# AdaLN second-gate weight streaming through the idle half of a gather buffer, and a single DRAM tile for the expert weight table

A Trainium2 kernel in Tile, reviewed for correctness before it was run.

## The reference

~~~python
import math
import jax
import jax.numpy as jnp
from jax import lax
import numpy as np
D_MODEL = 2048
BATCH = 1
SEQ = 256
DEPTH = 1
GRID_W = 64
CTX_LEN = 256
EPS = 1e-6
GMLP_GROUPS = 8
GMLP_CH = D_MODEL // 2 // GMLP_GROUPS
D_A = GMLP_GROUPS * GMLP_CH
CHUNK = 128
DIFF_HEADS = 8
DIFF_QK = D_MODEL // 4 // DIFF_HEADS
DIFF_V = 2 * DIFF_QK
D_QK = DIFF_HEADS * 2 * DIFF_QK
D_V = DIFF_HEADS * DIFF_V
ROPE_BASE = 10000.0
Q_BLOCK = 128
D_MIX = D_A + D_V
D_IN = 2 * D_A + 2 * D_QK + D_V
PEER_HEADS = 8
N_KEYS = 128
N_EXPERTS = N_KEYS * N_KEYS
PEER_DK = 256
PEER_TOPK = 16
PEER_BLOCK = 128
kernel_name = 'hybrid_gmlp_diffattn_peer_dit_block'
def rms_norm(x, g):
    xf = x.astype(jnp.float32)
    y = xf * lax.rsqrt(jnp.mean(xf * xf, axis=-1, keepdims=True) + EPS)
    return (y * g.astype(jnp.float32)).astype(x.dtype)
def group_layer_norm(v, g):
    B, L, _ = v.shape
    vf = v.astype(jnp.float32).reshape(B, L, GMLP_GROUPS, GMLP_CH)
    mu = jnp.mean(vf, axis=-1, keepdims=True)
    d = vf - mu
    y = d * lax.rsqrt(jnp.mean(d * d, axis=-1, keepdims=True) + EPS)
    return (y.reshape(B, L, D_A) * g.astype(jnp.float32)).astype(v.dtype)
def modulate(h, shift, scale):
    return h * (1 + scale) + shift
def adaln(cond, w, b):
    mod = jax.nn.silu(cond) @ w + b
    return [m[:, None, :] for m in jnp.split(mod, 6, axis=-1)]
def axial_rope(t):
    n_tok = t.shape[1]
    n_rows = n_tok // GRID_W
    rows = jnp.repeat(jnp.arange(n_rows, dtype=jnp.float32), GRID_W)
    cols = jnp.tile(jnp.arange(GRID_W, dtype=jnp.float32), n_rows)
    n_freq = DIFF_QK // 4
    inv = ROPE_BASE ** (-jnp.arange(n_freq, dtype=jnp.float32) / n_freq)
    ang = jnp.concatenate([rows[:, None] * inv, cols[:, None] * inv], axis=-1)
    cos = jnp.cos(ang)[None, :, None, None, :]
    sin = jnp.sin(ang)[None, :, None, None, :]
    te = t[..., 0::2].astype(jnp.float32)
    to = t[..., 1::2].astype(jnp.float32)
    out = jnp.stack([te * cos - to * sin, te * sin + to * cos], axis=-1)
    return out.reshape(t.shape).astype(t.dtype)
def qk_heads(z, g):
    B, L, _ = z.shape
    return rms_norm(z.reshape(B, L, DIFF_HEADS, 2, DIFF_QK), g)
def mixer_inputs(h, w_in, q_g, k_g, use_rope):
    B, L, _ = h.shape
    z = h @ w_in
    u_a, v_a, q, k, v = jnp.split(z, [D_A, 2 * D_A, 2 * D_A + D_QK, 2 * D_A + 2 * D_QK], axis=-1)
    q = qk_heads(q, q_g)
    k = qk_heads(k, k_g)
    if use_rope:
        q = axial_rope(q)
        k = axial_rope(k)
    return u_a, v_a, q, k, v.reshape(B, L, DIFF_HEADS, DIFF_V)
def context_kv(hc, w_in, k_g):
    B, L, _ = hc.shape
    z = hc @ w_in[:, 2 * D_A + D_QK:]
    k, v = jnp.split(z, [D_QK], axis=-1)
    return qk_heads(k, k_g), v.reshape(B, L, DIFF_HEADS, DIFF_V)
def chunk_gmlp(u, v, ln_g, ws, bs):
    B, L, _ = u.shape
    u = jax.nn.gelu(u, approximate=False)
    v = group_layer_norm(jax.nn.gelu(v, approximate=False), ln_g)
    vc = v.reshape(B, L // CHUNK, CHUNK, GMLP_GROUPS, GMLP_CH)
    mixed = jnp.einsum('gpq,bnqgc->bnpgc', ws, vc) + bs.T[None, None, :, :, None]
    return u * mixed.reshape(B, L, D_A)
def diff_lambda(lq1, lk1, lq2, lk2, lam_init):
    f32 = jnp.float32
    return (jnp.exp(jnp.sum(lq1.astype(f32) * lk1.astype(f32)))
            - jnp.exp(jnp.sum(lq2.astype(f32) * lk2.astype(f32))) + lam_init)
def diff_attention(q, k, v, lam):
    B, Lq = q.shape[0], q.shape[1]
    n_blk = Lq // Q_BLOCK
    qb = jnp.moveaxis(q.reshape(B, n_blk, Q_BLOCK, DIFF_HEADS, 2, DIFF_QK), 1, 0)
    scale = DIFF_QK ** -0.5
    def block(q_blk):
        s = jnp.einsum('bqhcd,bkhcd->bhcqk', q_blk, k).astype(jnp.float32) * scale
        p = jax.nn.softmax(s, axis=-1)
        a = p[:, :, 0] - lam * p[:, :, 1]
        return jnp.einsum('bhqk,bkhd->bqhd', a.astype(v.dtype), v)
    out = lax.map(block, qb)
    return jnp.moveaxis(out, 0, 1).reshape(B, Lq, DIFF_HEADS, DIFF_V)
def merge_mixers(a_out, attn, subln_g, lam_init, w_out):
    B, L = a_out.shape[0], a_out.shape[1]
    attn = rms_norm(attn, subln_g) * (1.0 - lam_init)
    return jnp.concatenate([a_out, attn.reshape(B, L, D_V)], axis=-1) @ w_out
def peer_ffn(h, wq, keys, u_tab, v_tab):
    B, L, D = h.shape
    hb = h.reshape(B * L // PEER_BLOCK, PEER_BLOCK, D)
    def block(ht):
        q = (ht @ wq).reshape(PEER_BLOCK, PEER_HEADS, 2, PEER_DK // 2)
        s = jnp.einsum('thcd,hcnd->thcn', q, keys).astype(jnp.float32)
        s_a, i_a = lax.top_k(s[:, :, 0], PEER_TOPK)
        s_b, i_b = lax.top_k(s[:, :, 1], PEER_TOPK)
        cand_s = (s_a[..., :, None] + s_b[..., None, :]).reshape(PEER_BLOCK, PEER_HEADS, PEER_TOPK * PEER_TOPK)
        cand_i = (i_a[..., :, None] * N_KEYS + i_b[..., None, :]).reshape(PEER_BLOCK, PEER_HEADS, PEER_TOPK * PEER_TOPK)
        top_s, pos = lax.top_k(cand_s, PEER_TOPK)
        idx = jnp.take_along_axis(cand_i, pos, axis=-1)
        gate = jax.nn.softmax(top_s, axis=-1)
        u_e = jnp.take(u_tab, idx, axis=0)
        act = jax.nn.gelu(jnp.einsum('thkd,td->thk', u_e, ht).astype(jnp.float32), approximate=False)
        v_e = jnp.take(v_tab, idx, axis=0)
        return jnp.einsum('thk,thkd->td', (gate * act).astype(v_tab.dtype), v_e)
    return lax.map(block, hb).reshape(B, L, D)
def setup_inputs(seed: int = 0) -> dict:
    key = jax.random.key(seed)
    ks = jax.random.split(key, 26)
    f32 = jnp.float32
    def nrm(k, shape, scale):
        return jax.random.normal(k, shape, f32) * scale
    D = D_MODEL
    return {
        'x': nrm(ks[0], (BATCH, SEQ, D), 1.0),
        'c': nrm(ks[1], (BATCH, D), 1.0),
        'ctx': nrm(ks[2], (BATCH, CTX_LEN, D), 1.0),
        'c_ctx': nrm(ks[3], (D,), 1.0),
        'w_ada': nrm(ks[4], (DEPTH, D, 6 * D), D ** -0.5),
        'b_ada': nrm(ks[5], (DEPTH, 6 * D), 0.02),
        'norm1_g': 1.0 + nrm(ks[6], (DEPTH, D), 0.05),
        'norm2_g': 1.0 + nrm(ks[7], (DEPTH, D), 0.05),
        'w_in': nrm(ks[8], (DEPTH, D, D_IN), D ** -0.5),
        'gmlp_ln_g': 1.0 + nrm(ks[9], (DEPTH, D_A), 0.05),
        'gmlp_ws': nrm(ks[10], (DEPTH, GMLP_GROUPS, CHUNK, CHUNK), 0.5 * CHUNK ** -0.5),
        'gmlp_bs': 1.0 + nrm(ks[11], (DEPTH, GMLP_GROUPS, CHUNK), 0.1),
        'q_norm_g': 1.0 + nrm(ks[12], (DEPTH, DIFF_QK), 0.05),
        'k_norm_g': 1.0 + nrm(ks[13], (DEPTH, DIFF_QK), 0.05),
        'lambda_q1': nrm(ks[14], (DEPTH, DIFF_QK), 0.1),
        'lambda_k1': nrm(ks[15], (DEPTH, DIFF_QK), 0.1),
        'lambda_q2': nrm(ks[16], (DEPTH, DIFF_QK), 0.1),
        'lambda_k2': nrm(ks[17], (DEPTH, DIFF_QK), 0.1),
        'subln_g': 1.0 + nrm(ks[18], (DEPTH, DIFF_V), 0.05),
        'w_out': nrm(ks[19], (DEPTH, D_MIX, D), D_MIX ** -0.5),
        'peer_wq': nrm(ks[20], (DEPTH, D, PEER_HEADS * PEER_DK), D ** -0.5),
        'peer_keys': nrm(ks[21], (DEPTH, PEER_HEADS, 2, N_KEYS, PEER_DK // 2), (PEER_DK // 2) ** -0.5),
        'peer_u': nrm(ks[22], (DEPTH, N_EXPERTS, D), D ** -0.5),
        'peer_v': nrm(ks[23], (DEPTH, N_EXPERTS, D), 0.5),
    }
def reference(x, c, ctx, c_ctx, w_ada, b_ada, norm1_g, norm2_g, w_in, gmlp_ln_g, gmlp_ws, gmlp_bs,
              q_norm_g, k_norm_g, lambda_q1, lambda_k1, lambda_q2, lambda_k2, subln_g, w_out,
              peer_wq, peer_keys, peer_u, peer_v):
    for l in range(DEPTH):
        lam_init = 0.8 - 0.6 * math.exp(-0.3 * l)
        lam = diff_lambda(lambda_q1[l], lambda_k1[l], lambda_q2[l], lambda_k2[l], lam_init)
        sh1, sc1, g1, sh2, sc2, g2 = adaln(c, w_ada[l], b_ada[l])
        mods_c = adaln(c_ctx[None, :], w_ada[l], b_ada[l])
        hc = modulate(rms_norm(ctx, norm1_g[l]), mods_c[0], mods_c[1])
        if l < DEPTH - 1:
            u_c, va_c, q_c, k_c, v_c = mixer_inputs(hc, w_in[l], q_norm_g[l], k_norm_g[l], False)
        else:
            k_c, v_c = context_kv(hc, w_in[l], k_norm_g[l])
        h = modulate(rms_norm(x, norm1_g[l]), sh1, sc1)
        u_a, v_a, q, k, v = mixer_inputs(h, w_in[l], q_norm_g[l], k_norm_g[l], True)
        a_out = chunk_gmlp(u_a, v_a, gmlp_ln_g[l], gmlp_ws[l], gmlp_bs[l])
        attn = diff_attention(q, jnp.concatenate([k_c, k], axis=1), jnp.concatenate([v_c, v], axis=1), lam)
        x_new = x + g1 * merge_mixers(a_out, attn, subln_g[l], lam_init, w_out[l])
        h2 = modulate(rms_norm(x_new, norm2_g[l]), sh2, sc2)
        x_new = x_new + g2 * peer_ffn(h2, peer_wq[l], peer_keys[l], peer_u[l], peer_v[l])
        if l < DEPTH - 1:
            a_c = chunk_gmlp(u_c, va_c, gmlp_ln_g[l], gmlp_ws[l], gmlp_bs[l])
            attn_c = diff_attention(q_c, k_c, v_c, lam)
            ctx = ctx + mods_c[2] * merge_mixers(a_c, attn_c, subln_g[l], lam_init, w_out[l])
            hc2 = modulate(rms_norm(ctx, norm2_g[l]), mods_c[3], mods_c[4])
            ctx = ctx + mods_c[5] * peer_ffn(hc2, peer_wq[l], peer_keys[l], peer_u[l], peer_v[l])
        x = x_new
    return x
_drawn_inputs = setup_inputs
def setup_inputs(seed=0):
    import zlib
    import numpy as np
    out = dict(_drawn_inputs(seed))
    spreads = {}
    factors = {'gmlp_ln_g': 3.135, 'q_norm_g': 3.893, 'k_norm_g': 3.839, 'lambda_q1': 7.591}
    for name, (base, spread) in spreads.items():
        noise = np.random.default_rng([zlib.crc32(name.encode()), seed]).standard_normal(out[name].shape)
        drawn = base * np.exp(spread * noise) if base else spread * noise
        out[name] = jnp.asarray(drawn.astype(out[name].dtype))
    for name, factor in factors.items():
        out[name] = (out[name] * factor).astype(out[name].dtype)
    return out
~~~

## The kernel before

This version passed the check below.

Parts that the change does not touch are left out, as marked.

~~~python
from contextlib import ExitStack
import numpy as np
import concourse.bass as bass
import concourse.tile as tile
from concourse import mybir
from concourse.masks import make_identity
from concourse._compat import with_exitstack
F32 = mybir.dt.float32
F32R = mybir.dt.float32r
U32 = mybir.dt.uint32
BF = mybir.dt.bfloat16
AF = mybir.ActivationFunctionType
ALU = mybir.AluOpType
AX = mybir.AxisListType
PSUM = bass.MemoryType.PSUM
DRAM = bass.MemoryType.DRAM
P = 128
D = 2048
KT = D // P
T = 256
TT = T // P
H = 8
DQ = 64
EPS = 1e-6
LAM0 = 0.2
NE = 128
TOPK = 16
NEG = -3.0e38
NG = 8
LAG = 32
TB = 16
TD = 192
GT = 64
HP = 400
UX = 8
RA = 3
NSPL = 3
NRAW = 5
AP_ = (4,)
WU = True
UJ = [0, 2, 4, 5, 7, 8, 9, 11, 12, 13, 14, 15]
UE = 5
DL = 1
RQ = 'y'
ANCH = 1
LEAD = 3
RL = 6
PIECES = [[0, 4], [4, 4], [8, 2], [10, 2], [12, 2], [14, 2]]
FK = [2, 0, 2, 1]
FV = [2, 2, 3, 2]
NF = [[1, 1], [1, 2], [1, 1], [1, 2], [1, 1], [1, 2], [1, 0], [1, 2], [1, 1], [1, 2], [1, 1], [1, 2], [1, 1], [1, 2], [1, 1], [2, 2], [0, 0], [0, 0]]
# ... lines 52 to 54 left out
HV = [7, 9, 14, 15]
UP = 1
HB = [1, 1, 2, 2, 2, 2, 2, 2, 2]
WP = 2
WO = False
SEGS = ((0, 1, 16, 0), (1, 3, 8, 16), (4, 4, 4, 40), (8, 8, 1, 56))
NC = 64
@with_exitstack
def dit_block(ctx: ExitStack, tc: tile.TileContext, xT, ctxT, cT, wad1, wada, bada, n1g, n2g,
              wkvq, wu, lng, wsT, gbs, qg, kg, lams, slg, rope, ctab, wout, wq, keysT, ut, vt, b5, utab, vtab, out):
    nc = tc.nc
    mm = nc.tensor.matmul
    V, S, G = nc.vector, nc.scalar, nc.gpsimd
    const = ctx.enter_context(tc.tile_pool(name="const", bufs=1))
    bigp = ctx.enter_context(tc.tile_pool(name="bigp", bufs=6))
    rawp = ctx.enter_context(tc.tile_pool(name="rawp", bufs=NRAW))
    splp = ctx.enter_context(tc.tile_pool(name="splp", bufs=NSPL))
    small = ctx.enter_context(tc.tile_pool(name="small", bufs=8))
    psz = ctx.enter_context(tc.tile_pool(name="psz", bufs=4, space=PSUM))
    psm = ctx.enter_context(tc.tile_pool(name="psm", bufs=2, space=PSUM))
    psn = ctx.enter_context(tc.tile_pool(name="psn", bufs=2, space=PSUM))
    dram = ctx.enter_context(tc.tile_pool(name="dram", bufs=T // TB, space=DRAM))
    phase = ExitStack()
    work = phase.enter_context(tc.tile_pool(name="work_a", bufs=1))
    def big(shape, dt=F32):
        return bigp.tile(shape, dt, tag="big", name="big")
    def w2(shape, dt=F32):
        return work.tile(shape, dt, tag="w2", name="w2", bufs=W2)
    def w1(shape=(P, T), dt=F32):
        return work.tile(list(shape), dt, tag="w1", name="w1", bufs=4)
    def s8(shape=(P, 8)):
        return small.tile(list(shape), F32, tag="s8", name="s8")
    def s1():
        return small.tile([P, 1], F32, tag="s1", name="s1")
    def z512():
        return psz.tile([P, 512], F32, tag="z", name="z")
    def m512():
        return psm.tile([P, 512], F32, tag="m", name="m")
    def n512():
        return psn.tile([P, 512], F32, tag="n", name="n")
    W2 = 7
    def load(src):
        r = rawp.tile([P, 1024], F32, tag="raw", name="raw")
# ... lines 98 to 100 left out
    def split(src, raw=None):
        raw = raw or load(src)
        hi = splp.tile([P, 1024], F32R, tag="hi", name="hi")
        lo = splp.tile([P, 1024], F32R, tag="lo", name="lo")
# ... lines 105 to 108 left out
    def mm3(ps, ah, al, bh, bl, first, last):
        mm(ps, ah, bh, start=first, stop=False)
        mm(ps, ah, bl, start=False, stop=False)
        mm(ps, al, bh, start=False, stop=last)
    def mm2(ps, wh, wl, act, first, last, n=T):
        mm(ps[:, :2 * n], wh, act[:, :, :n], start=first, stop=last)
        mm(ps[:, :n], wl, act[:, 0, :n], start=False, stop=last, skip_group_check=True)
    def fold(ps, dst, n=T):
        t = w1([P, n])
        S.copy(t, ps[:, n:2 * n])
        V.tensor_tensor(dst, ps[:, :n], t, op=ALU.add)
    ct = const.tile([P, KT, 2], F32, name="ct")
    nc.scalar.dma_start(ct, cT)
    xs, ctxs = big([P, KT, T]), big([P, KT, T])
    for src, dst in ((xT, xs), (ctxT, ctxs)):
        for i in range(2):
            nc.sync.dma_start(dst[:, 8 * i:8 * i + 8, :], src[:, 8 * i:8 * i + 8, :])
    ident = const.tile([P, P], F32, name="ident")
    make_identity(nc, ident)
    ones_d = const.tile([P, P], F32, name="ones_d")
    G.memset(ones_d, 1.0 / D)
    ones_1 = const.tile([P, P], F32, name="ones_1")
    G.memset(ones_1, 1.0)
    iota = const.tile([P, P], F32, name="iota")
    G.iota(iota, pattern=[[1, P]], base=0, channel_multiplier=0, allow_small_or_imprecise_dtypes=True)
    eps = const.tile([P, 1], F32, name="eps")
    G.memset(eps, EPS)
    cs = const.tile([P, KT, 32], F32, name="cs")
    G.memset(cs, 0.0)
    S.activation(cs[:, :, 0:2], ct, AF.Silu)
    ba = const.tile([P, 6, KT], F32, name="ba")
    nc.scalar.dma_start(ba, bada)
    g1n = const.tile([P, KT], F32, name="g1n")
    nc.scalar.dma_start(g1n, n1g)
    g2n = const.tile([P, KT], F32, name="g2n")
    nc.scalar.dma_start(g2n, n2g)
    lg_sb = const.tile([P, 8], F32, name="lg_sb")
    nc.scalar.dma_start(lg_sb, lng)
    sl_sb = const.tile([P, 1], F32, name="sl_sb")
    nc.scalar.dma_start(sl_sb, slg)
    tabs = const.tile([P, 32], F32, name="tabs")
    nc.scalar.dma_start(tabs, ctab.to_broadcast([P, 32]))
    mods = const.tile([P, 3, KT], F32, name="mods")
    def rms_scale(src, ones):
        ps = m512()
        acc = w2([P, 2, T])
        S.activation(acc, src[:, 0:2, :], AF.Square)
        for k2 in range(1, KT // 2):
            sq = w2([P, 2, T])
            S.activation(sq, src[:, 2 * k2:2 * k2 + 2, :], AF.Square)
            V.tensor_tensor(acc, acc, sq, op=ALU.add)
        yield
        for i in range(2):
            mm(ps[:, :T], ones, acc[:, i, :], start=(i == 0), stop=(i == 1))
        rb = rms_recip(ps)
        for k4 in range(4):
            v = src[:, 4 * k4:4 * k4 + 4, :]
            V.tensor_tensor(v, v, rb[:, None, :].to_broadcast([P, 4, T]), op=ALU.mult)
    def rms_recip(ps):
        sd = w1()
        S.activation(sd, ps[:, :T], AF.Sqrt, bias=eps)
        rb = w1()
        V.reciprocal(rb, sd)
        return rb
    def row_cols(sb, dst, m):
        tp = m512()
        for q in range(4):
            nc.tensor.transpose(tp[:, q * P:(q + 1) * P], sb[:, q * P:(q + 1) * P], ident)
        tv = tp.rearrange("p (q j r) -> p q j r", q=4, r=32)
        V.tensor_tensor(dst.rearrange("p (j q) -> p q j", q=4), tv[:, :, :, 0],
                        ba[:, m, :].rearrange("p (j q) -> p q j", q=4), op=ALU.add)
    def mod_row(acc, m):
        sb = w2([P, 512])
        V.tensor_copy(sb, acc)
        row_cols(sb, mods[:, m - 2, :], m)
    c1 = const.tile([P, KT], F32, name="c1")
    mq = const.tile([P, KT, 2, 2], F32, name="mq")
    gs1 = const.tile([P, KT, 2], F32, name="gs1")
    lmm = [None]
    def adaln_part(k0, n):
        acc = n512()
        w = n * P
        nk = 4 // n
        last = KT // nk - 1
        for i in range(last + 1):
            src = wad1[4 * k0 + i]
            if i % RA == 1:
                r = work.tile([P, 1024], F32, tag="ra", name="ra", bufs=2)
                nc.sync.dma_start(r, src)
            else:
                r = load(src)
            for kk in range(nk):
                k = i * nk + kk
                for m in range(2):
                    g = 32 * (2 * (k % 2) + m)
                    c = (2 * kk + m) * w
                    lmm[0] = mm(acc[g:g + 32, :w], cs[:, k, :], r[:, c:c + w], start=(k < 2), stop=(k >= KT - 2))
            yield
        sb = w2([P, w])
        V.tensor_copy(sb, acc[:, :w])
        tp = m512()
        for q in range(n):
            nc.tensor.transpose(tp[:, q * P:(q + 1) * P], sb[:, q * P:(q + 1) * P], ident)
        tv = tp[:, :w].rearrange("p (q g r) -> p q g r", q=n, r=32)
        ks = slice(k0, k0 + n)
        V.tensor_tensor(mq[:, ks], tv[:, :, 0:2, 0:2],
                        ba[:, 0:2, ks].rearrange("p m q -> p q m")[:, :, :, None].to_broadcast([P, n, 2, 2]), op=ALU.add)
        V.tensor_tensor(mq[:, ks], tv[:, :, 2:4, 0:2], mq[:, ks], op=ALU.add)
        V.scalar_tensor_tensor(gs1[:, ks, :], mq[:, ks, 1, :], 1.0, g1n[:, ks, None].to_broadcast([P, n, 2]),
                               op0=ALU.add, op1=ALU.mult)
    def adaln_g2():
        acc = z512()
        for k in range(KT):
            for i in range(2):
                r = load(wada[3, k, i])
                for jj in range(2):
                    g = 32 * (2 * i + jj)
                    mm(acc[g:g + 32, :], cs[:, k, :], r[:, jj * 512:(jj + 1) * 512], start=(k == 0),
                       stop=(k == KT - 1))
                yield
        S.copy(g2s, acc)
    def adaln_dve(m):
        acc = work.tile([P, D], F32, tag="ada", name="ada", bufs=1)
        for k in range(KT):
            for i in range(2):
                r = work.tile([P, 1024], F32, tag="ra", name="ra", bufs=2)
                {'g': G, 's': S, 'y': nc.sync}[RQ].dma_start(r, wada[m - 2, k, i])
                a = acc[:, i * 1024:(i + 1) * 1024]
                if k == 0:
                    V.tensor_scalar(a, r, c1[:, k:k + 1], None, op0=ALU.mult)
                else:
                    V.scalar_tensor_tensor(a, r, c1[:, k:k + 1], a, op0=ALU.mult, op1=ALU.add)
            yield
        ps = m512()
        for j in range(4):
            mm(ps[32 * j:32 * j + 32, :], ones_1[:, 0:32], acc[:, j * 512:(j + 1) * 512], start=True, stop=True)
        mod_row(ps, m)
    def adaln_pe(m):
        acc = n512()
        for k in range(KT):
            for i in range(2):
                r = work.tile([P, 1024], F32, tag="ra", name="ra", bufs=2)
                {'g': G, 's': S, 'y': nc.sync}[RQ].dma_start(r, wada[m - 2, k, i])
                for jj in range(2):
                    g = 32 * (2 * i + jj)
                    mm(acc[g:g + 32, :], cs[:, k, :], r[:, jj * 512:(jj + 1) * 512], start=(k == 0),
                       stop=(k == KT - 1))
            yield
        mod_row(acc, m)
    rms = [rms_scale(v, ones_d) for v in (xs, ctxs)]
    for r in rms:
        next(r)
    gq_sb = work.tile([P, DQ], F32, name="gq_sb")
    nc.scalar.dma_start(gq_sb, qg.to_broadcast([P, DQ]))
    gk_sb = work.tile([P, DQ], F32, name="gk_sb")
    nc.scalar.dma_start(gk_sb, kg.to_broadcast([P, DQ]))
    lm_sb = w2([P, 4, DQ])
    nc.scalar.dma_start(lm_sb, lams.to_broadcast([P, 4 * DQ]).rearrange("p (a d) -> p a d", d=DQ))
    rp = work.tile([P, TT, 2, 32], F32, name="rp")
    nc.scalar.dma_start(rp, rope)
    rtab = {}
    for nm, g in (("q", gq_sb), ("k", gk_sb)):
        for i in range(2):
            tb = work.tile([P, TT, 2, 32], F32, name=f"tb{nm}{i}")
            for t in range(TT):
                V.tensor_tensor(tb[:, t], g.rearrange("p (a d) -> p a d", a=2),
                                rp[:, t, i:i + 1, :].to_broadcast([P, 2, 32]), op=ALU.mult)
            rtab[nm, i] = tb
    lsum = const.tile([P, 2], F32, name="lsum")
    ljunk = w2([P, 2, DQ])
    V.tensor_tensor(ljunk, lm_sb.rearrange("p (a b) d -> p a b d", b=2)[:, :, 0, :],
                    lm_sb.rearrange("p (a b) d -> p a b d", b=2)[:, :, 1, :], op=ALU.mult)
    V.tensor_reduce(lsum, ljunk, axis=AX.X, op=ALU.add)
    sl8 = const.tile([P, 1], F32, name="sl8")
    V.tensor_scalar(sl8, sl_sb, 1.0 - LAM0, None, op0=ALU.mult)
    def hsplit(v, hs, k0, n):
        o = hs[k0 // 8][:, k0 % 8:k0 % 8 + n]
        S.copy(o[:, :, 0, :], v)
        return V.tensor_sub(o[:, :, 1, :], v, o[:, :, 0, :])
    hc = [big([P, 8, 2, T], F32R) for _ in range(2)]
    hx = [big([P, 8, 2, T], F32R) for _ in range(2)]
    def make_h(k0, n):
        for src, r, dst in ((ctxs, 1, hc), (xs, 0, hx)):
            for k2 in range(k0, k0 + n, 2):
                o = dst[k2 // 8][:, k2 % 8:k2 % 8 + 2]
                for i in range(2):
                    k = k2 + i
                    S.activation(o[:, i, 0, :], src[:, k, :], AF.Identity, scale=gs1[:, k, r:r + 1],
                                 bias=mq[:, k, 0, r:r + 1])
                    V.tensor_scalar(src[:, k, :], src[:, k, :], gs1[:, k, r:r + 1], mq[:, k, 0, r:r + 1],
# ... lines 299 to 301 left out
    def chain(ms, f):
        for m in ms:
            yield from f(m)
    ada = {3: chain((2, 3, 4)[:3 - len(AP_)], adaln_dve), 4: chain(AP_, adaln_pe)}
    def fill(m, n=1):
# ... lines 307 to 316 left out
    def tok_steps(c, k2, tl, ps, raw=None):
        hi, lo = split(wkvq[c, k2 // 2, k2 % 2], raw)
        for kk in range(2):
            k = 2 * k2 + kk
            wh, wl = hi[:, kk * 512:(kk + 1) * 512], lo[:, kk * 512:(kk + 1) * 512]
            for t in tl:
                hs, tt = toks[t]
                h = hs[k // 8][:, k % 8, :, tt * P:(tt + 1) * P]
                mm3(ps[t], h[:, 0, :], h[:, 1, :], wh, wl, k == 0, k == KT - 1)
                yield
    def tok_part(*a):
        for _ in tok_steps(*a):
# ... lines 329 to 366 left out
    vtok = work.tile([P, 4, 1024], F32, name="vtok")
# ... lines 368 to 377 left out
    for i, (k0, n) in enumerate(PIECES):
# ... lines 379 to 382 left out
        else:
            with tc.issue_after(ins.ins):
                V.tensor_copy(c1, cs[:, :, 0])
        na = 4 * PIECES[i + 1][1] if i + 1 < len(PIECES) else 0
        done = 0
        st = 0
        for k2 in range(k0 // 2, (k0 + n) // 2):
            for c, tl, ps in ((0, (0, 1, 2, 3), pk), (4, (2, 3), pq)):
                for _ in tok_steps(c, k2, tl, ps):
                    while done < LEAD + na * st // (6 * n):
                        next(nxt, None)
                        done += 1
                    st += 1
        for _ in nxt:
            pass
# ... lines 398 to 418 left out
    lexp = const.tile([P, 2], F32, name="lexp")
    S.activation(lexp, lsum, AF.Exp)
    nlam = const.tile([P, 1], F32, name="nlam")
# ... lines 422 to 424 left out
    ssq = const.tile([P, TT, H], F32, name="ssq")
    def att_scores(h, t):
        pr, zz = [], []
        for c in range(2):
            sp = z512()
            mm(sp, qTt[c * DQ:(c + 1) * DQ, h, t * P:(t + 1) * P], kTt[c * DQ:(c + 1) * DQ, h, :],
               start=True, stop=True)
            mx = s1()
# ... lines 433 to 439 left out
            V.reciprocal(rz, zt)
            pr.append(p)
            zz.append(rz)
        V.tensor_tensor(zz[1], zz[1], nlam, op=ALU.mult)
        S.activation(pr[1], pr[1], AF.Copy, scale=zz[1])
# ... lines 445 to 453 left out
    def att_out(h, t, aT):
        op = m512()
        for kc in range(4):
            mm(op[:, :P], aT[:, kc, :], vtok[:, kc, h * P:(h + 1) * P], start=(kc == 0), stop=(kc == 3))
        V.tensor_copy(obt[:, t, h * P:(h + 1) * P], op[:, :P])
        junk = w1([P, P])
# ... lines 460 to 489 left out
    def gmlp_mix(t):
        vv = va[:, t].rearrange("p (g c) -> p g c", c=P)
        for g4 in range(2):
            ps = m512()
            for gi in range(4):
                g = 4 * g4 + gi
                mm(ps[:, gi * P:(gi + 1) * P], vv[:, g, :], ws_sb[:, g, :], start=True, stop=True)
            for gi in range(4):
                g = 4 * g4 + gi
                V.scalar_tensor_tensor(vv[:, g, :], ps[:, gi * P:(gi + 1) * P], lg_sb[:, g:g + 1],
                                       bs_sb[:, g, :], op0=ALU.mult, op1=ALU.add)
    def fillers():
        for c in (5, 6, 7):
            ps = {t: z512() for t in (2, 3)}
            for k2 in range(8):
                tok_part(c, k2, (2, 3), ps)
                if k2 < 7:
                    yield
            for t in (2, 3):
                if c == 5:
                    qk_post(ps[t], t, "q", qTt, 4, t - 2)
                else:
                    (V.tensor_copy if t % 2 else S.copy)(va[:, t - 2, (c - 6) * 512:(c - 5) * 512], ps[t])
            yield
        for j in range(8):
            ps = z512()
            for half in range(2):
# ... lines 517 to 527 left out
                if j == 4 and half == 0:
                    for t in range(TT):
                        gmlp_mix(t)
                yield
    fl = fillers()
    def run_f(n):
# ... lines 534 to 564 left out
    for hp in range(H // 2):
# ... lines 566 to 572 left out
        V.scalar_tensor_tensor(hl, tv, sl8, hh, op0=ALU.mult, op1=ALU.subtract)
    xn = big([P, KT, T])
    for i in range(2):
        nc.scalar.dma_start(xn[:, 8 * i:8 * i + 8, :], xT[:, 8 * i:8 * i + 8, :])
    rms2 = n512()
    sqa = work.tile([P, T], F32, name="sqa")
    drain(4)
    gs2 = const.tile([P, KT], F32, name="gs2")
    V.scalar_tensor_tensor(gs2, mods[:, 2, :], 1.0, g2n, op0=ALU.add, op1=ALU.mult)
    xg = [big([P, 8, 2, T + 2], F32R) for _ in range(2)]
    for g in range(4):
        ps = {}
        for kh in range(2):
            for jp in (2 * g, 2 * g + 1):
                for i in range(2):
# ... lines 588 to 593 left out
                    if kh == 1:
# ... lines 595 to 601 left out
                        S.activation(sq, xn[:, j, :], AF.Square)
                        if 0 < j < KT - 1:
                            V.tensor_tensor(sqa, sqa, sq, op=ALU.add)
                        o = xg[j // 8][:, j % 8]
                        S.activation(o[:, 0, :T], xn[:, j, :], AF.Copy, scale=gs2[:, j:j + 1])
                        V.scalar_tensor_tensor(o[:, 1, :T], xn[:, j, :], gs2[:, j:j + 1], o[:, 0, :T],
                                               op0=ALU.mult, op1=ALU.subtract)
    mm(rms2[:, :T], ones_d, sqa, start=True, stop=False)
    drain(3)
    for kh in range(2):
# ... lines 612 to 622 left out
    q_first(0, 0)
    mm(rms2[:, :T], ones_d, sq, start=False, stop=True)
    r2 = rms_recip(rms2)
    q_first(0, 1)
    xd = dram.tile([P, TT, D], F32, tag="xd", name="xd", bufs=1)
    def xn_rows(b):
# ... lines 629 to 633 left out
        xr = work.tile([P, TT, T], F32, tag="ob", name="xr", bufs=3)
        S.copy(xr, tp.rearrange("p (t d) -> p t d", t=TT))
        nc.scalar.dma_start(xd[:, :, b * T:(b + 1) * T], xr)
    h2 = [big([P, 8, 2, T], F32R) for _ in range(2)]
    gb0 = big([P, 2, D])
    hrow = gb0[:, 0]
    k0 = 0
    for n in HB:
# ... lines 642 to 652 left out
        td = w1([P, n, 2, GT])
        S.copy(td, t[:, :, None, TD:].to_broadcast([P, n, 2, GT]))
        for i in range(n):
            k = k0 + i
# ... lines 657 to 663 left out
    for j in range(WP):
# ... lines 665 to 669 left out
        qp = const.tile([P, T], F32, name=f"qp{j}")
        V.tensor_tensor(qp, wps[j][:, :T], r2, op=ALU.mult)
        V.tensor_scalar(qp, qp, qb, None, op0=ALU.add)
        wqp.append(qp)
    phase.close()
    gep = ctx.enter_context(tc.tile_pool(name="gep", bufs=LAG // NG + 1))
    wtp = ctx.enter_context(tc.tile_pool(name="wtp", bufs=1))
    late = ctx.enter_context(tc.tile_pool(name="late", bufs=1))
    seld = late.tile([P, 2, GT], F32, name="seld")
    fold64 = late.tile([P, GT], F32, name="fold64")
    for i in range(2):
        V.tensor_copy(seld[:, i, :], ident[:, GT:])
    V.tensor_tensor(fold64, ident[:, :GT], ident[:, GT:], op=ALU.add)
    g2s = cs.rearrange("p k c -> p (k c)")
    iu = late.tile([P, GT], U32, name="iu")
    gate = late.tile([P, GT], F32, name="gate")
    dots = late.tile([P, GT], F32, name="dots")
    work = phase.enter_context(tc.tile_pool(name="work_b", bufs=1))
    W2 = 1
    keys = big([P, 16, NE])
    nc.scalar.dma_start(keys, keysT)
    tk = big([P, 4096])
# ... lines 692 to 721 left out
    def scores(j, qp):
        sp = m512()
        for t in range(TT):
            mm(sp[:, t * P:(t + 1) * P], qp[:, t * P:(t + 1) * P], keys[:, j, :], start=True, stop=True)
        ss = w1()
        S.copy(ss, sp[:, :T])
# ... lines 728 to 739 left out
    def lookup(h0, nh):
# ... lines 741 to 757 left out
        def oht():
            return work.tile([P, ns, 16], BF, tag="oh", name="oh", bufs=4)
# ... lines 760 to 779 left out
            V.tensor_tensor(jf[:, t], pf[:, t], jf[:, t], op=ALU.subtract)
            V.tensor_reduce(dst[:, 0], ga, axis=AX.X, op=ALU.add)
            eq = oht()
            V.tensor_tensor(eq, flat(jf[:, t])[:, :, None].to_broadcast([P, ns, 16]),
                            iota[:, None, 0:16].to_broadcast([P, ns, 16]), op=ALU.is_equal)
            for h in range(nh):
                r = slice(h * TOPK, (h + 1) * TOPK)
                G.tensor_tensor(eq[:, r], eq[:, r], tkfv[:, t, h0 + h, 1, None, :].to_broadcast([P, TOPK, 16]),
                                op=ALU.mult)
            V.tensor_reduce(dst[:, 1], eq, axis=AX.X, op=ALU.add)
    gel = {}
    def gel_tile(a):
        if a % NG == 0:
            gel[a // NG] = gep.tile([P, NG, TD], F32, tag="ge", name="ge")
        return gel[a // NG][:, a % NG, :]
    def u_bank(a):
        return (m512 if a % 2 and a >= len(UJ) else n512)()
    def u_tile(a):
        if a >= NE:
            return
        ps = u_bank(a)
        feat_chunk(ut[a], h2, ps, True, TD)
        fold(ps, gel_tile(a), TD)
    u_next = 0
    def rows_of(h0):
        ps = m512()
        mm(ps[:, :96], seld.rearrange("p a b -> p (a b)"), expi[:, :, 1, h0 * TOPK:(h0 + 2) * TOPK],
           start=True, stop=True)
        sv = late.tile([P, 3, 2, TOPK], F32, tag="sv", name="sv", bufs=2)
        S.copy(sv, ps[:, :96].rearrange("p (c h s) -> p c h s", c=3, h=2))
        c0 = h0 // 2 * TOPK
        for hf in range(2):
            r = slice(hf * GT, (hf + 1) * GT)
            V.scalar_tensor_tensor(iu[r, c0:c0 + TOPK], sv[r, 0, hf, :], float(NE), sv[r, 1, hf, :],
                                   op0=ALU.mult, op1=ALU.add)
            V.tensor_copy(gate[r, c0:c0 + TOPK], sv[r, 2, hf, :])
    def topk(j, qp):
        scores(j, qp)
        if j % 2:
            cands(j // 2)
        if j % 4 == 3:
            lookup(j // 2 - 1, 2)
            late_rows.append(j // 2 - 1)
        elif j % 4 == 1 and late_rows:
            rows_of(late_rows.pop(0))
    gbufs, rows_done, late_rows = [], [0], []
    def gather(n):
        if n >= 2 * GT:
            return
        s = n % GT
        G.indirect_dma_start(out=gbufs[n % 3], out_offset=None, in_=(utab if n < GT else vtab),
                             in_offset=bass.IndirectOffsetOnAxis(ap=iu[:, s:s + 1], axis=0))
    def row_steps():
        for n in range(2 * GT):
            buf = gbufs[n % 3]
            s = n % GT
            if n < GT:
                V.scalar_tensor_tensor(buf, buf, 1.0, hrow, op0=ALU.mult, op1=ALU.mult, accum_out=dots[:, s:s + 1])
                if n % TOPK == TOPK - 1:
                    c = slice(s + 1 - TOPK, s + 1)
                    S.activation(dots[:, c], dots[:, c], AF.Gelu)
                    V.tensor_tensor(gate[:, c], gate[:, c], dots[:, c], op=ALU.mult)
            elif s == 0:
                V.tensor_scalar(hrow, buf, gate[:, s:s + 1], None, op0=ALU.mult)
            else:
                V.scalar_tensor_tensor(hrow, buf, gate[:, s:s + 1], hrow, op0=ALU.mult, op1=ALU.add)
            gather(n + 3)
            rows_done[0] += 1
            yield
    pend = []
    g2 = adaln_g2()
    for j in range(16):
        if j >= WP:
            for _ in range(2 + j % 2):
                next(g2, None)
        pend.append((j, q_tile(j)))
        if len(pend) > DL:
            topk(*pend.pop(0))
        if j < 8:
            xn_rows(j)
        if j == 11:
            gb1 = big([P, 2, D])
            gbufs += [gb0[:, 1], gb1[:, 0], gb1[:, 1]]
        if j in UJ:
            u_tile(u_next)
            u_next += 1
    while pend:
        topk(*pend.pop(0))
    for _ in g2:
        pass
    rs = row_steps()
    for n in range(3):
        gather(n)
    def row(n=1):
        for _ in range(n):
            with tc.issue_after(anchor[0].ins):
                next(rs, None)
    for i in range(UE):
        u_tile(u_next)
        u_next += 1
    while late_rows:
        rows_of(late_rows.pop(0))
    u_base = u_next
    for c in range(3):
        tp = n512()
        for t in range(TT):
            nc.tensor.transpose(tp[:, t * P:(t + 1) * P], expi[:, c, t, :], ident)
        S.copy(eT[:, c, :], tp[:, :T])
    wd = []
    stg = big([P, 2, NE, TB])
    NTB = TD // TB
    for tb in range(NTB):
        st = stg[:, tb % 2]
        for t4 in range(TB // 4):
            t0 = tb * TB + t4 * 4
            ob4 = work.tile([P, 4, P], F32, tag="ob", name="ob", bufs=3)
            if t4 % 2:
                for i in range(4):
                    S.activation(ob4[:, i, :], iota, AF.Abs, scale=-1.0, bias=eT[:, 1, t0 + i:t0 + i + 1])
                S.activation(ob4, ob4, AF.Relu, scale=-1.0, bias=1.0)
            else:
                V.tensor_tensor(ob4, iota[:, None, :].to_broadcast([P, 4, P]),
                                eT[:, 1, t0:t0 + 4, None].to_broadcast([P, 4, P]), op=ALU.is_equal)
            ps = z512()
            for i in range(4):
                pa = work.tile([P, P], F32, tag="pa", name="pa", bufs=6)
                (G if i % 2 else V).tensor_scalar(pa, iota, eT[:, 0, t0 + i:t0 + i + 1], eT[:, 2, t0 + i:t0 + i + 1],
                                op0=ALU.is_equal, op1=ALU.mult)
                mm(ps[:, i * P:(i + 1) * P], ob4[:, i, :], pa, start=True, stop=True)
            S.copy(st[:, :, t4 * 4:t4 * 4 + 4], ps.rearrange("p (t a) -> p a t", t=4))
            while u_next < u_base + (t0 + 4) * (LAG - u_base) // TD:
                u_tile(u_next)
                u_next += 1
        wdt = dram.tile([P, NE, TB], F32, tag="wd", name="wd")
        nc.scalar.dma_start(wdt, st)
        wd.append(wdt)
    wts = {}
    def w_load(gr):
        if gr >= NE // NG:
            return
        wt = wtp.tile([P, NTB, NG, TB], F32, tag="wt", name="wt")
        for c in range(NTB):
            nc.scalar.dma_start(wt[:, c], wd[c][:, gr * NG:(gr + 1) * NG, :])
        wts[gr] = wt
    gts = {}
    def w_steps(gr):
        if gr >= NE // NG:
            return
        if gr % 2:
            gt = work.tile([P, NG, 2 * TD], F32R, tag="gt", name="gt", bufs=1)
        else:
            gt = big([P, NG, 2 * TD], F32R)
        gts[gr] = gt
        g = gel.pop(gr)
        with tc.issue_after(hi_at[0].ins):
            S.activation(g, g, AF.Gelu)
        yield
        wt = wts.pop(gr)
        gv = g.rearrange("p i (c t) -> p i c t", t=TB)
        with tc.issue_after(anchor[0].ins):
            V.tensor_tensor(gv, gv, wt.rearrange("p c i t -> p i c t"), op=ALU.mult)
        yield
        with tc.issue_after(hi_at[0].ins):
            S.copy(gt[:, :, :TD], g)
        yield
        with tc.issue_after(anchor[0].ins):
            V.tensor_sub(gt[:, :, 2 * P:], g[:, :, :P], gt[:, :, :P])
            V.tensor_sub(gt[:, :, TD:2 * P], g[:, :, P:], gt[:, :, P:TD])
        yield
        with tc.issue_after(hi_at[0].ins):
            w_load(gr + 1)
    def u_steps():
        for a in range(u_next, NE):
            ps = u_bank(a)
            for half in range(2):
                feat_half(ut[a][half], h2[half], ps, half == 0, half == 1, True, TD)
                if half:
                    fold(ps, gel_tile(a), TD)
                yield a - 1 + half
    def v_unit(gr, dq, gt, between):
        pa, pb = z512(), z512()
        for pr in range(4):
            hi, lo = split(vt[gr, dq, pr])
            for ii in range(2):
                i = 2 * pr + ii
                sl = slice(ii * 512, ii * 512 + 512)
                mm3(pa, gt[:, i, :P], gt[:, i, 2 * P:], hi[:, sl], lo[:, sl], i == 0, i == NG - 1)
                g = gt[:, i, P:2 * P]
                mm(pb, g, hi[:, sl], start=(i == 0), stop=False)
                mm(pb, g, lo[:, sl], start=False, stop=(i == NG - 1))
            between()
        return pa, pb
    NGR = NE // NG
    w_load(0)
    ws = w_steps(0)
    for i in range(UX):
        u_tile(u_next)
        u_next += 1
        if i % 2:
            row()
        if i >= 2:
            next(ws, None)
    phase.close()
    work = phase.enter_context(tc.tile_pool(name="work_c", bufs=1, reuse_waits="tile"))
    us = u_steps()
    done, wst = [0, 0, 0], [None]
    want = [2 * (NE - u_next), 2 * GT - rows_done[0]]
    def between():
        c = done[0] % 16
        if c == 4:
            wst[0] = w_steps(done[0] // 16 + 1)
        if c >= 4 and c % 2 == 0:
            next(wst[0], None)
# ... lines 993 to 996 left out
        while done[2] * 226 < want[1] * min(done[0], 226):
            row()
            done[2] += 1
    acc = big([P, 2, D])
    def scale_acc(ds):
        V.tensor_tensor(acc[:, 0, ds], acc[:, 0, ds], g2r[:, ds], op=ALU.mult)
        V.tensor_tensor(acc[:, 0, ds], acc[:, 0, ds], xl[:, 0, ds], op=ALU.add)
    for gr in range(NGR):
        gt = gts.pop(gr)
        last = gr == NGR - 1
        if last:
            (g2r, tms), xl = [v[:, i] for v in [big([P, 2, D])] for i in range(2)], big([P, 2, D])
            nc.scalar.dma_start(xl, xd)
            nc.scalar.dma_start(gb1[:, 1], b5.to_broadcast([P, D]))
        for dq in range(4):
            ds = slice(dq * 512, dq * 512 + 512)
            if last and dq == 3:
                scale_acc(ds)
            ps = v_unit(gr, dq, gt, between)
            if last:
                if dq == 0:
                    for j in range(4):
                        js = slice(j * 512, (j + 1) * 512)
                        pg = m512()
                        mm(pg, ones_1[32 * j:32 * j + 1, :], g2s[32 * j:32 * j + 1, :], start=True, stop=True)
                        V.tensor_tensor(g2r[:, js], pg, gb1[:, 1, js], op=ALU.add)
                if dq < 3:
                    scale_acc(ds)
                V.tensor_tensor(acc[:, 1, ds], acc[:, 1, ds], ps[1], op=ALU.add)
                pf = m512()
                mm(pf[:GT, :], fold64, acc[:, 1, ds], start=True, stop=True)
                mm(pf[GT:, :], fold64, hrow[:, ds], start=True, stop=True)
                for t, p in ((0, ps[0]), (1, pf)):
                    tm = (gb1[:, 0] if t else tms)[:, ds]
                    V.tensor_tensor(tm, p, g2r[:, ds], op=ALU.mult)
                    V.tensor_tensor(tm, tm, (xl[:, 1, ds] if t else acc[:, 0, ds]), op=ALU.add)
                    nc.sync.dma_start(out[:, t, ds], tm)
                continue
            for t in range(2):
                if gr == 0:
                    S.copy(acc[:, t, ds], ps[t])
                else:
                    V.tensor_tensor(acc[:, t, ds], acc[:, t, ds], ps[t], op=ALU.add)
    phase.close()
def _c(a):
    return np.ascontiguousarray(a)
def _layout(i):
# ... lines 1044 to 1046 left out
    def kmaj(a):
        return _c(a.reshape(KT, P, -1).transpose(1, 0, 2))
    f["xT"] = kmaj(i["x"][0].T)
    f["ctxT"] = kmaj(i["ctx"][0].T)
    f["cT"] = kmaj(np.stack([i["c"][0], i["c_ctx"]], axis=1))
    wa = i["w_ada"][0].reshape(KT, P, 6, D)
    f["wad1"] = _c(np.concatenate([wa[:, :, :2, k0 * P:(k0 + n) * P].reshape(4 * n, 4 // n, P, 2, n * P).swapaxes(1, 2)
                                   .reshape(4 * n, P, 1024) for k0, n in PIECES]))
    f["wada"] = _c(wa[:, :, 2:6].transpose(2, 0, 1, 3))
    f["bada"] = _c(i["b_ada"][0].reshape(6, KT, P).transpose(2, 0, 1))
    f["n1g"] = _c(i["norm1_g"][0].reshape(KT, P).T)
    f["n2g"] = _c(i["norm2_g"][0].reshape(KT, P).T)
    w = i["w_in"][0]
    perm = np.concatenate([np.arange(0, DQ, 2), np.arange(1, DQ, 2)])
# ... lines 1061 to 1064 left out
    def colt(a):
        n = a.shape[1] // P
        return _c(a.reshape(KT, P, n, P).transpose(2, 1, 0, 3)).reshape(n, P, 2048)
    f["wu"] = colt(wu)
    f["lng"] = _c(i["gmlp_ln_g"][0].reshape(8, P).T)
# ... lines 1070 to 1078 left out
    ang = np.concatenate([(pos // 64).astype(np.float32)[:, None] * inv,
                          (pos % 64).astype(np.float32)[:, None] * inv], axis=1)
    cs = np.stack([np.cos(ang), np.sin(ang)], axis=1).astype(np.float32)
    f["rope"] = _c(cs.reshape(TT, P, 2, 32).transpose(1, 0, 2, 3))
    f["wout"] = _c(i["w_out"][0].reshape(2, 8, P, 8, 2, P).transpose(3, 0, 2, 4, 1, 5)).reshape(8, 2, P, 2048)
    st = [c0 + i * nj for (_, ni, nj, c0) in SEGS for i in range(ni)]
    f["ctab"] = np.array([st + list(np.diff([0] + st))], np.float32)
    f["wq"] = colt(i["peer_wq"][0])
    f["keysT"] = _c(i["peer_keys"][0].transpose(3, 0, 1, 2).reshape(P, 16, NE))
    f["ut"] = _c(i["peer_u"][0].reshape(NE, NE, KT, P).transpose(0, 3, 2, 1)).reshape(NE, P, 2048)
    f["vt"] = _c(i["peer_v"][0].reshape(NE // NG, 4, 2, NE, 4, 512).transpose(0, 4, 1, 3, 2, 5)
                 ).reshape(NE // NG, 4, 4, P, 1024)
    f["b5"] = _c(i["b_ada"][0].reshape(6, D)[5:6])
    for n in ("wada", "wkvq", "wu", "wout", "wq", "ut"):
        f[n] = halves(f[n])
    f["utab"] = _c(i["peer_u"][0])
    f["vtab"] = _c(i["peer_v"][0])
    return f
_ORDER = ["xT", "ctxT", "cT", "wad1", "wada", "bada", "n1g", "n2g", "wkvq", "wu", "lng", "wsT", "gbs", "qg", "kg",
          "lams", "slg", "rope", "ctab", "wout", "wq", "keysT", "ut", "vt", "b5", "utab", "vtab"]
def kernel(**inputs):
# ... lines 1100 to 1103 left out
    args = {n: nc.dram_tensor(f"in_{n}", f[n].shape, mybir.dt.from_np(f[n].dtype), kind="ExternalInput").ap()
            for n in _ORDER}
    o = nc.dram_tensor("out_0", (P, TT, D), F32, kind="ExternalOutput").ap()
# ... lines 1107 to 1111 left out
~~~

## The change

The change takes the `g2` adaLN weight loads out of the shared `raw` ring. They are streamed by GpSimd-issued DMAs through two 4 KiB halves of `gb0[:, 1]`, which stays idle until the row gathers begin. It also replaces the twelve DRAM tiles of the routing weight table with one tile `[P, 12, NE, TB]`. Each `w_load` then becomes one DMA instead of twelve, which saves issue time on the scalar queue.

~~~diff
--- before.py
+++ after.py
@@ -215,18 +215,23 @@
                         ba[:, 0:2, ks].rearrange("p m q -> p q m")[:, :, :, None].to_broadcast([P, n, 2, 2]), op=ALU.add)
         V.tensor_tensor(mq[:, ks], tv[:, :, 2:4, 0:2], mq[:, ks], op=ALU.add)
         V.scalar_tensor_tensor(gs1[:, ks, :], mq[:, ks, 1, :], 1.0, g1n[:, ks, None].to_broadcast([P, n, 2]),
                                op0=ALU.add, op1=ALU.mult)
-    def adaln_g2():
+    def adaln_g2(buf):
         acc = z512()
-        for k in range(KT):
-            for i in range(2):
-                r = load(wada[3, k, i])
-                for jj in range(2):
-                    g = 32 * (2 * i + jj)
-                    mm(acc[g:g + 32, :], cs[:, k, :], r[:, jj * 512:(jj + 1) * 512], start=(k == 0),
-                       stop=(k == KT - 1))
-                yield
+        def fetch(n):
+            if n < 2 * KT:
+                G.dma_start(buf[:, n % 2], wada[3, n // 2, n % 2])
+        for n in range(2):
+            fetch(n)
+        for n in range(2 * KT):
+            k, i = n // 2, n % 2
+            for jj in range(2):
+                g = 32 * (2 * i + jj)
+                mm(acc[g:g + 32, :], cs[:, k, :], buf[:, i, jj * 512:(jj + 1) * 512], start=(k == 0),
+                   stop=(k == KT - 1))
+            fetch(n + 2)
+            yield
         S.copy(g2s, acc)
     def adaln_dve(m):
         acc = work.tile([P, D], F32, tag="ada", name="ada", bufs=1)
         for k in range(KT):
@@ -846,9 +851,9 @@
             gather(n + 3)
             rows_done[0] += 1
             yield
     pend = []
-    g2 = adaln_g2()
+    g2 = adaln_g2(gb0[:, 1].rearrange("p (i c) -> p i c", i=2))
     for j in range(16):
         if j >= WP:
             for _ in range(2 + j % 2):
                 next(g2, None)
@@ -884,9 +889,9 @@
         tp = n512()
         for t in range(TT):
             nc.tensor.transpose(tp[:, t * P:(t + 1) * P], expi[:, c, t, :], ident)
         S.copy(eT[:, c, :], tp[:, :T])
-    wd = []
+    wd = dram.tile([P, TD // TB, NE, TB], F32, tag="wd", name="wd", bufs=1)
     stg = big([P, 2, NE, TB])
     NTB = TD // TB
     for tb in range(NTB):
         st = stg[:, tb % 2]
@@ -909,18 +914,15 @@
             S.copy(st[:, :, t4 * 4:t4 * 4 + 4], ps.rearrange("p (t a) -> p a t", t=4))
             while u_next < u_base + (t0 + 4) * (LAG - u_base) // TD:
                 u_tile(u_next)
                 u_next += 1
-        wdt = dram.tile([P, NE, TB], F32, tag="wd", name="wd")
-        nc.scalar.dma_start(wdt, st)
-        wd.append(wdt)
+        nc.scalar.dma_start(wd[:, tb], st)
     wts = {}
     def w_load(gr):
         if gr >= NE // NG:
             return
         wt = wtp.tile([P, NTB, NG, TB], F32, tag="wt", name="wt")
-        for c in range(NTB):
-            nc.scalar.dma_start(wt[:, c], wd[c][:, gr * NG:(gr + 1) * NG, :])
+        nc.scalar.dma_start(wt, wd[:, :, gr * NG:(gr + 1) * NG, :])
         wts[gr] = wt
     gts = {}
     def w_steps(gr):
         if gr >= NE // NG:
~~~

## The check

The check is the build for the chip, then a run in the instruction-level simulator with its race detector on. The run must end, and the outputs must be finite and agree with the reference within bounds. The ways it can end:

A. it passes
B. a data race: two accesses to the same memory (SBUF, PSUM or DRAM) that nothing orders, a PSUM bank conflict among them
C. a semaphore race: a wait that different increments can meet, or an increment or clear that is not ordered with a wait and can change what the wait sees
D. deadlock or hang: instructions wait on each other for ever, whether the build finds the cycle, the simulator stops, or the run times out
E. NaN or inf turns up in an output or on the way
F. wrong values: finite, but they differ from the reference by more than the check allows
G. a read of memory that was never written or still holds another tile's data, or an access out of bounds
H. the build refuses the kernel: no space, an operand or instruction that the hardware rules do not allow, or a check of the builder such as low-precision accumulation
I. the chip stops the program with an error

## The review, before the run

**Streaming buffer `gb0[:, 1]`.** It is `[P, 2048]` F32, and the rearrange to `[P, 2, 1024]` gives two 4 KiB halves. `buf[:, n % 2]` matches the `[P, 1024]` source that `load(wada[3, k, i])` used to take.
- Trip n multiplies from half `n % 2`. It then calls `fetch(n + 2)`, which writes that same half.
- The write comes after the read in the code, so Tile sees matmul-after-fetch (RAW) and fetch-after-matmul (WAR) on one tile.
- Fetches run n = 0..31 and the guard `n < 2 * KT` stops 32 and 33. Each half is filled 16 times and consumed 16 times, so nothing unwritten is read.

**Handover to the gathers.** `gbufs += [gb0[:, 1], gb1[:, 0], gb1[:, 1]]` only makes views at j = 11, while g2 is still running.
- The first gather is written after `for _ in g2: pass`.
- The generator needs 33 `next` calls. The loop from j = 2 to 15 gives 7·2 + 7·3 = 35, so it ends inside j = 15.
- `gather(0)` overwrites both halves and is ordered behind matmuls 30 and 31 by WAR. Gathers 1 and 2 may go early, but they write `gb1`.
- `hrow` is `gb0[:, 0]`, disjoint from the stream.
- A hidden scratch use of `gb0[:, 1]` between j = 2 and 15 would be clobbered. In the code shown, only `gbufs` names that half.

**Slots.** `gb0` lives at least until the row steps end, as before, because `hrow` and `gbufs` need it. Even if a dependency-free early fetch runs soon, the tiles then live (`xn`, two `xg`, two `h2`, `gb0`) make 6, which is `bufs=6`. The `raw` ring only loses users.

**Deadlock.** Fetch n+2 needs matmul n, which needs fetch n, and the first two fetches need nothing but the slot. GpSimd may stall on PE, but no edge returns. `acc = z512()` holds one of four z banks over the same span as before.

**PSUM and numerics.** The four outputs `acc[g:g + 32, :]` sit in four different quadrants. Flags are `start=(k == 0)` and `stop=(k == KT - 1)`, with the same operands and order of sums. The Trainium skill's PSUM page makes the cleared region bank × written quadrant, so the four groups do not clear each other. `S.copy(g2s, acc)` still overwrites `cs` after its last use as weights.

**DRAM tile `wd`.** Twelve writes `wd[:, tb]` of `[P, 128, 16]` cover it completely before `w_load(0)`. Each read `wd[:, :, gr * NG:(gr + 1) * NG, :]` overlaps all twelve.
- The Trainium skill's DMA page says sharing a queue does not order a DMA read after a DMA write. The completion semaphore must do it, and Tile has these as RAW edges on one tile.
- The first read may need waits on several DMA semaphores. `nc.scalar.dma_start(xl, xd)` already reads one DRAM tile assembled from eight writes.
- `stg[:, tb % 2]` reuse is still WAR against the write DMA of trip tb − 2.

**Shapes.** Source and `wt` are both `[P, 12, 8, 16]`. The DRAM strides are 24576, 2048, 16, 1. The inner pair merges to runs of 128 floats, and 12·2048 = 24576 lets the partition and tb dimensions merge too.
- SBUF is contiguous, 1536 per partition. Balanced, that is three dimensions, the same form as the passing write `xd[:, :, b * T:(b + 1) * T]` from `xr`.
- 1536 runs of 512 bytes are about 96 per engine, far from any descriptor limit.
- The index `wd[p, tb, a, t]` becomes `wt[p, c, i, t]`, as the old per-`c` loads placed it.

**`wt`, bufs = 1.** `w_load(gr + 1)` follows the multiply that reads `wts[gr]`, so the slot wait is met by earlier work.

**Space.** DRAM use is 128·12·128·16·4 = 12.6 MB, the same as the twelve tiles before. SBUF is unchanged.

Least trust: the borrowed half `gb0[:, 1]` and its handover to the gathers. The order of code there is right, and each overlap is within one tile.

Chances: A 0.89, B 0.02, C 0.01, D 0.025, E 0.005, F 0.02, G 0.01, H 0.015, I 0.005.

Forecast: A.

## The result

The version passed the check. It also gave the right result on a Trainium2 chip.

## Which parts matter

Each of these was run through the same check:

- the change without its part at lines 913 to 915 (from `wdt = dram.tile([P, NE, TB], F32, tag="wd", name="wd")`) of the kernel before: was refused by the build ("AssertionError: In a pool, same tags must have the same bufs, align_bytes and offset, but bufs 16 != 1 or align_bytes 32 != 32 or offset None != None for wd /   line 1112, in kernel: dit_block(tc, *[args[n] for n in _ORDER], o) /   line 918, in dit_block: wdt = dram.tile([P, NE, TB], F32, tag="wd", name="wd")")
- the change without its part at lines 921 to 922 (from `for c in range(NTB):`) of the kernel before: was refused by the build ("AssertionError: in_.size() = 1536, out.size() = 16384 in_.shape = (12, 8, 16), out.shape = (128, 8, 16) /   line 1111, in kernel: dit_block(tc, *[args[n] for n in _ORDER], o) /   line 976, in dit_block: w_load(0)")

## Why

The change has two independent halves, and the pass covers both. Five places carried the risk.

**The two halves of `gb0[:, 1]`.** In trip n of `adaln_g2` the two matmuls read `buf[:, i, ...]` with `i = n % 2`. Only then does `fetch(n + 2)` write `buf[:, n % 2]`, the same half.
- All these accesses are views of one tile, so Tile records the fetch as a write after the read, and the next matmul on that half as a read after that write.
- Fetches run for n = 0 to 31, because `if n < 2 * KT` drops 32 and 33, and each half is filled and used 16 times.
- A small slip would be to call `fetch(n + 2)` above the matmuls. Tile would keep that order faithfully, and each trip n from 0 to 29 would multiply with block n + 2: wrong values, not a race (not run).

**The handover to the row gathers.** `gather(0)` writes `gbufs[0]`, which is `gb0[:, 1]`.
- The generator has 32 yields, so its `S.copy(g2s, acc)` runs in the 33rd `next`. The loop makes 32 calls by the end of j = 14, so the 33rd is the first call at j = 15.
- Even without that count, `for _ in g2: pass` stands before the first `gather(n)`. The overwrite is therefore later in code order than every matmul on the buffer.
- With the gathers written above that drain and a slower pull rate, weights would have been fetched over gathered rows (not run).

**The DRAM tile `wd`.** Each trip writes `wd[:, tb]`, and 12 trips fill all of it. `w_load(0)` comes after the loop, and every `w_load` reads a slice that overlaps all 12 writes, so its order rests on Tile's dependencies within one tile.

The two left-out runs show that neither the write nor the read of this tile could stay as it was beside the new declaration.
- With the old per-trip tile kept under the same tag, the build stopped at "bufs 16 != 1".
- With the old loop in `w_load` kept, `wd[c]` picks a partition instead of a chunk. The build reported `in_.shape = (12, 8, 16)` against `(128, 8, 16)`.

Both slips are caught before simulation. They say nothing about ordering.

**The layout of the merged load.** `wd[:, :, gr * NG:(gr + 1) * NG, :]` and `wt` are both `[128, 12, 8, 16]`, in the order partition, chunk, expert row, token. Element `wd[p, tb, a, t]` lands where the old per-chunk load put it, so the multiply through `wt.rearrange("p c i t -> p i c t")` sees the same numbers.

**Numerics of `g2`.** Weights, order of accumulation and the `start`/`stop` flags are unchanged. The four outputs `acc[g:g + 32, :]` keep their separate quadrants.

The evidence leaves some things open. No run takes out the `adaln_g2` half alone, so its safety rests on reading the code plus the overall pass. That no left-out line uses `gb0[:, 1]` during the stream is supported by the pass but not visible. Nothing shown tells whether the kernel became faster.

## On a chip

The version also gave the right result on a Trainium2 chip, so correctness is not left to the simulator alone. What stays open is time: the Trainium skill's page "SBUF — State Buffer" says that DMAs issued from GpSimd can be starved of descriptor generation while VectorE runs in a 2-port mode, and the new `G.dma_start` stream is of that kind. No timing is shown.

## The review in hindsight

The forecast was right. The deciding step was the handover: the review counted 33 needed `next` calls against 35 made, and placed the first gather after `for _ in g2: pass`. With the read-then-refill order inside one trip, that covers the new sharing of SBUF, as far as the lines shown go.

The review also matched the shapes of the merged `w_load` and followed an element from `wd` to `wt`. The left-out run with the old load loop shows why that matters, since there the shapes no longer agreed.

It marked the borrowed half as least trusted and said what could still hurt it, a scratch use in lines left out. That was a fair limit.

## What to carry to other kernels

When an idle buffer is borrowed for a stream in a Tile kernel, check three things in code order: each refill stands after the last read of the block it replaces, the stream is drained before the owner's first write, and the guard on the prefetch stops at the last block. Where a generator is pulled from a loop, count its yields against the calls and look for a final drain.

When several tiles are merged into one, the declaration, every writer and every reader must change together. In the runs above, leaving out the writer's part or the reader's part was refused by the build.
